# A change to a kernel

A Trainium2 kernel in raw Bass. Each change is traced through the code before it is run; then its result is given, and at the end why.

## The inputs

From the reference program:

~~~python
D_MODEL = 1024
BATCH = 1
SEQ = 512
DEPTH = 1
N_META = 16
EPS = 1e-6
ATT_HEADS = 8
ATT_HEAD_DIM = 64
ATT_WIDTH = ATT_HEADS * ATT_HEAD_DIM
Q_BLOCK = 128
HGRN_HEADS = 8
HGRN_K = 128
HGRN_V = 128
HGRN_KEY_WIDTH = HGRN_HEADS * HGRN_K
HGRN_WIDTH = HGRN_HEADS * HGRN_V
HGRN_CHUNK = 64
N_GROUPS = 4
EXPERTS_PER_GROUP = 8
N_EXPERTS = N_GROUPS * EXPERTS_PER_GROUP
TOP_K = 2
EXPERT_FF = 512
MOE_BLOCK = 128
IN_SIZES = (ATT_WIDTH, ATT_WIDTH, ATT_WIDTH, ATT_HEADS, HGRN_KEY_WIDTH, HGRN_KEY_WIDTH, HGRN_WIDTH, HGRN_WIDTH, D_MODEL, D_MODEL)
IN_WIDTH = sum(IN_SIZES)
D_FF = 2816
FOURIER_GROUPS = 8
FOURIER_GROUP_DIM = 64
D_FOURIER = FOURIER_GROUPS * FOURIER_GROUP_DIM
D_SCONV = 512
SCONV_WIDTH = 3
DN_HEADS = 4
DN_HEAD_DIM = 128
D_DN = DN_HEADS * DN_HEAD_DIM
DN_CONV_WIDTH = 3
CHUNK = 64
N_BRANCH = 3
PROJ_SIZES = (D_FOURIER, 3 * D_SCONV, 3 * D_DN, D_DN, 2 * DN_HEADS, 2 * DN_HEADS, N_BRANCH * D_MODEL)
_drawn_inputs = setup_inputs
def setup_inputs(seed=0):
    out = dict(first_inputs(seed))
    for name, value in second_inputs(seed + 1).items():
        if name != "x":
            out[name + "_2"] = value
    return out
def setup_inputs(seed=0):
    import zlib
    import numpy as np
    out = dict(_drawn_inputs(seed))
    spreads = {}
    factors = {'hgrn_norm_w': 3.416, 'b_router_group': 6.093, 'b_router_expert': 4.662, 'dn_norm_2': 3.91}
    for name, (base, spread) in spreads.items():
        noise = np.random.default_rng([zlib.crc32(name.encode()), seed]).standard_normal(out[name].shape)
        drawn = base * np.exp(spread * noise) if base else spread * noise
        out[name] = jnp.asarray(drawn.astype(out[name].dtype))
    for name, factor in factors.items():
        out[name] = (out[name] * factor).astype(out[name].dtype)
    return out
~~~

## The kernel

This version passes the check below. Parts that the changes do not touch are left out, as marked.

~~~python
from contextlib import ExitStack
import numpy as np
import concourse.bass as bass
from concourse import mybir
F32 = mybir.dt.float32
F32R = mybir.dt.float32r
I32 = mybir.dt.int32
U32 = mybir.dt.uint32
ALU = mybir.AluOpType
ACT = mybir.ActivationFunctionType
AX = mybir.AxisListType.X
MUL, ADD, SUB, MAX = ALU.mult, ALU.add, ALU.subtract, ALU.max
D, NM, S, L = 1024, 16, 512, 528
# ... lines 14 to 33 left out
    at, n = {}, 0
    for name, w in widths.items():
        at[name] = n
# ... lines 37 to 85 left out
    def next(self):
        self.n += 1
        return self.sem
# ... lines 89 to 91 left out
    def at(self, n):
        return self.sem, self.base + n
    def last(self):
        return self.sem, self.base + self.n
class Signals:
    def __init__(self, nc):
        self.nc, self.idle, self.open, self.count = nc, {}, [], 0
    def take(self, engine, name):
        idle = self.idle.setdefault(engine, [])
        if idle:
            sem, base = idle.pop(0)
        else:
            self.count += 1
            sem, base = self.nc.alloc_semaphore(f"{engine}_{name}{self.count}"), 0
        s = Sig(sem, base, engine)
        self.open.append(s)
        return s
    def pe(self, name):
        return self.take("pe", name)
    def dve(self, name):
        return self.take("dve", name)
    def act(self, name):
        return self.take("act", name)
# ... lines 115 to 125 left out
class K:
    def __init__(self, nc, a, out):
        self.nc, self.a, self.out = nc, a, out
        self.P, self.V, self.A, self.G, self.SP = nc.tensor, nc.vector, nc.scalar, nc.gpsimd, nc.sync
        self.sig = Signals(nc)
        self.ps = nc.alloc_psum_tensor("ps", [128, 8, 512], F32).ap()
# ... lines 132 to 142 left out
        self.ident = self.con["id"]
        self.wf, self.wr = sb("wf", [128, 8, 8]), sb("wr", [128, 8, 36])
        self.hT = sb("hT", [128, 8, L])
        self.uT, self.ul = self.both("uT", [128, 8, L])
# ... lines 147 to 153 left out
        at = -(-self.nc.sbuf_base // 32) * 32
        x = st.enter_context(self.nc.sbuf_tensor(name, shape, F32)).ap() if st else self.sb(name, shape)
        return x, self.nc.alloc_sbuf_tensor_at(name + "r", shape, F32R, offset=at).ap()
    def at(self, name, shape, offset, dt=F32):
        return self.nc.alloc_sbuf_tensor_at(name, shape, dt, offset=offset).ap()
    def high(self, st, name):
        self.uh = st.enter_context(self.nc.sbuf_tensor(name, [128, 8, L], F32R)).ap()
    def mm(self, out, lhsT, rhs, start, stop):
        return self.P.matmul(out, lhsT, rhs, start=start, stop=stop, skip_group_check=True)
# ... lines 163 to 171 left out
    def take(self, *banks):
        for value in dict.fromkeys(v for b in banks for v in self.until[b]):
            self.P.wait_ge(*value)
        for b in banks:
            self.until[b] = ()
# ... lines 177 to 193 left out
    def take_back(self, n):
        first = len(self.slots) - n
        self.order = [s for s in self.order if s < first]
        self.idle_landed += [(self.landed[s], self.landings[s]) for s in range(first, first + n)]
    def load(self, src, n, *readers_done):
        s = self.order.pop(0)
        self.order.append(s)
        for value in self.reuse[s]:
            self.SP.wait_ge(*value)
        self.SP.dma_start(self.slots[s][0][:, 0:n], src).then_inc(self.landed[s], 16)
# ... lines 204 to 213 left out
    def join(self, *sigs):
        for eng in (self.P, self.V, self.A, self.G):
            for s in sigs:
                eng.wait_ge(*s.last())
# ... lines 218 to 226 left out
def linear(k, b, w, x, r0, r1, first=None):
    for t in range(len(w)):
        if first:
            k.P.wait_ge(*first.at(t + 1))
# ... lines 231 to 233 left out
def linear3(k, b, w, xh, xl, r0, r1, first=None, at=0):
    wh, wl = w
    n = len(wh)
    for t in range(n):
        if first:
            k.P.wait_ge(*first.at(at + t + 1))
# ... lines 240 to 244 left out
def beside3(k, parts, banks, ws, xh, xl, r0, r1, t):
    ins = []
    k.P.wait_ge(*parts.high.at(t + 1))
# ... lines 248 to 259 left out
class Norm:
# ... lines 261 to 263 left out
        sig = k.sig
        self.square, self.sumsq, self.log, self.root = sig.act("square"), sig.pe("sumsq"), sig.act("log"), sig.act("root")
        self.scaled = sig.dve("scaled")
# ... lines 267 to 294 left out
    def gathered_pe(self):
        k = self.k
        k.take(6, 7)
        k.P.wait_ge(*self.gathered.at(7))
        for j, (c0, c1) in enumerate(split(0, self.n)):
            ins = k.mm(k.ps[:, 6 + j, 0:c1 - c0], k.ones, k.rb[:, c0:c1], True, True)
        ins.then_inc(self.sumsq.next(), 1)
        k.give((6, 7), self.log.at(1))
# ... lines 303 to 312 left out
        k.A.activation(rb, rb, ACT.Exp, scale=-0.5).then_inc(self.root.next(), 1)
    def scale_dve(self, x, w, out, m, *values):
        k = self.k
        after(k.V, *values)
        if m == 0:
            k.V.wait_ge(*self.root.at(1))
        k.V.scalar_tensor_tensor(out=out[:, m, self.r0:L], in0=x[:, m, self.r0:L], scalar=w[m],
                                 in1=k.rb[:, 0:self.n], op0=MUL, op1=MUL).then_inc(self.scaled.next(), 1)
# ... lines 321 to 326 left out
class Entry:
    def __init__(self, k, r0, gains, y, hi, lo, ahead):
        self.k, self.r0, self.n, self.gains, self.W = k, r0, L - r0, gains, ahead
        self.y, self.hi, self.lo = y, hi, lo
        sig = k.sig
# ... lines 332 to 335 left out
    def high_act(self, m, added):
        k, c = self.k, slice(self.r0, L)
        k.A.wait_ge(*added.at(m + 1))
        k.A.activation(self.hi[:, m, c], k.hT[:, m, c], ACT.Copy, scale=self.gains[m]).then_inc(self.parts.high.next(), 1)
    def low_dve(self, m):
        k, c = self.k, slice(self.r0, L)
        k.V.wait_ge(*self.parts.high.at(m + 1))
        k.V.scalar_tensor_tensor(out=self.lo[:, m, c], in0=k.hT[:, m, c], scalar=self.gains[m],
                                 in1=self.hi[:, m, c].bitcast(F32), op0=MUL, op1=SUB).then_inc(self.parts.low.next(), 1)
# ... lines 345 to 372 left out
        k.A.activation(rb, rb, ACT.Exp, scale=-0.5).then_inc(self.root.next(), 1)
class Split:
    def __init__(self, k, name):
        self.k, self.place, self.size, self.before = k, [], [], {}
# ... lines 377 to 389 left out
    def cast_act(self, i):
        if i < len(self.place):
            self.k.A.wait_ge(*self.k.there(self.place[i]))
            self.k.A.copy(self.halves(i)[0], self.part(i)).then_inc(self.cast.next(), 1)
    def rest_dve(self, i):
        if i < len(self.place):
            self.k.V.wait_ge(*self.cast.at(i + 1))
            high, low = self.halves(i)
            self.k.V.tensor_tensor(low, self.part(i), high.bitcast(F32), SUB).then_inc(self.rest.next(), 1)
# ... lines 399 to 403 left out
        self.before[i] = j
# ... lines 405 to 411 left out
class Parts:
    def __init__(self, k, name):
        self.k, self.high, self.low = k, k.sig.act("high" + name), k.sig.dve("low" + name)
    def high_act(self, src, h, *values, scale=1.0):
        after(self.k.A, *values)
        (self.k.A.copy(h, src) if scale == 1.0 else self.k.A.mul(h, src, scale)).then_inc(self.high.next(), 1)
    def low_dve(self, src, h, l, i, *values, scale=1.0):
        V, h = self.k.V, h.bitcast(F32)
        after(V, *values)
        V.wait_ge(*self.high.at(i + 1))
        (V.tensor_tensor(l, src, h, SUB) if scale == 1.0 else V.scalar_tensor_tensor(
            out=l, in0=src, scalar=scale, in1=h, op0=MUL, op1=SUB)).then_inc(self.low.next(), 1)
def setup(k):
# ... lines 425 to 430 left out
    for m in range(4):
        k.SP.dma_start(k.hT[:, 2 * m:2 * m + 2, :], a["hT"][:, 2 * m:2 * m + 2, :]).then_inc(k.ld_h[m].landing(), 16)
# ... lines 433 to 442 left out
    def act(self, W):
        k = self.k
        for m in range(8):
            self.n.square_act(k.hT, m, k.ld_h[m // 2].last())
        W.cast_act(0)
        W.cast_act(1)
        self.n.root_act()
        for m in range(8):
            self.n.high_act(self.parts, m)
    def pe(self):
        for m in range(8):
            self.n.sum_pe(m)
    def dve(self, read, W):
        k = self.k
        W.rest_dve(0)
        W.rest_dve(1)
        for m in range(10):
            if m < 8:
                self.n.scale_dve(k.hT, [k.vec["mix"][:, i:i + 1] for i in range(8)], k.uT, m, k.ld_h[m // 2].last())
            if m >= 2:
                self.n.low_dve(self.parts, m - 2, read.at(m - 1))
class Attention:
# ... lines 465 to 472 left out
        self.prob, self.probT = sb("P", [128, 3, L]), sb("PT", [128, 3, 5, 128])
        self.sm = sb("sm", [128, 3, 4])
        sig = k.sig
# ... lines 476 to 484 left out
        self.W = Split(k, "a")
        k.lend(*k.both("amore", [128, 3, SLOT], st))
        self.bank = {}
# ... lines 488 to 493 left out
    def pe(self):
        k, P = self.k, self.k.P
        P.wait_ge(*k.ld_wf.last())
        self.bank["forget"] = b = k.pair()
        for t in range(8):
            P.wait_ge(*self.norm.scaled.at(t + 1))
            for j, (c0, c1) in enumerate(split(0, L)):
                ins = k.mm(k.ps[0:8, b + j, 0:HF], k.wf[:, t, :], k.uT[:, t, c0:c1], t == 0, t == 7)
            ins.then_inc(self.forget.next(), 1)
        k.give((b, b + 1), self.gate_dve.at(1))
        self.project_pe(0)
        for n in range(len(self.TODO) + 2):
            if n < len(self.TODO):
                if n % 8 == 3 and n < 24:
                    self.project_pe(n // 8 + 1)
                self.score_pe(n)
            if 1 <= n <= len(self.TODO):
                self.turn_pe(n - 1)
            if n >= 2:
                self.value_pe(n - 2)
    def project_pe(self, p):
        k, W = self.k, self.W
# ... lines 516 to 529 left out
        P = k.P
# ... lines 531 to 537 left out
    def score_pe(self, n):
        k, P = self.k, self.k.P
# ... lines 540 to 550 left out
        k.mm(k.ps[:, b + 1, 0:128], k.ident, k.con["tri"], False, True).then_inc(self.score.next(), 1)
        k.give((b, b + 1), self.exp.at(n + 1))
    def turn_pe(self, n):
        k, P = self.k, self.k.P
# ... lines 555 to 562 left out
        k, P = self.k, self.k.P
# ... lines 564 to 576 left out
    def act(self):
        k, A = self.k, self.k.A
# ... lines 579 to 584 left out
        A.activation(f1, f1, ACT.Exp, scale=-1.0).then_inc(g.next(), 1)
        A.wait_ge(*g.last())
        A.activation(f1, f1, ACT.Ln, bias=1.0).then_inc(g.next(), 1)
        self.project_act(0)
        for n in range(len(self.TODO) + 2):
# ... lines 590 to 599 left out
            if 1 <= n <= len(self.TODO):
                m = n - 1
                A.wait_ge(*self.turned.at(m + 1))
                A.copy(self.probT[0:NM, m % 3, 0, :], k.ps[0:NM, self.bank["turn", m] + 1, 0:128]).then_inc(
                    self.turn_act.next(), 1)
            if n >= 2 and (n - 2) % 8 == 7:
                p = (n - 2) // 8
                A.wait_ge(*self.value.at(n - 1))
                A.copy(self.oaT[:, p, :], k.ps[:, 6, :]).then_inc(self.o_out.next(), 1)
    def score_view(self, b, q):
        return self.k.ps[:, b:b + 2, :].rearrange("p a c -> p (a c)")[:, 512 - NM - 128 * q:640]
    def project_act(self, p):
        k, A, i = self.k, self.k.A, p % 2
        W = self.W
# ... lines 614 to 622 left out
        A.copy(two(self.vd), k.wide(self.bank["v", p])).then_inc(self.vd_out.next(), 1)
# ... lines 624 to 626 left out
        A.copy(self.va[0:NM, i, 0, :], k.ps[0:NM, b + 1, 0:128]).then_inc(self.v_out.next(), 1)
    def dve(self):
        k, V = self.k, self.k.V
# ... lines 630 to 669 left out
        k, V, i = self.k, self.k.V, p % 2
# ... lines 671 to 687 left out
        sig = k.sig
        self.prod = sig.pe("bprod")
        self.sigm, self.mixed = sig.act("bsigm"), sig.dve("bmixed")
        self.part, self.chunk, self.bank = {}, {}, {}
    def load(self, W, m):
        k = self.k
        self.W = W
# ... lines 695 to 697 left out
    def pe(self, m, pair):
        k, P = self.k, self.k.P
        wh, wl = self.W.halves_pe(self.part[m])
        self.bank["gate", m] = b = pair()
        for t in range(8):
            for p, (w, x) in enumerate(((wh, k.uh), (wh, k.ul), (wl, k.uh))):
                ins = k.mm(k.ps[:, b, :], w[t], x[:, t, NM:L], t == 0 and p == 0, t == 7 and p == 2)
            if t < 7:
                yield 1
        ins.then_inc(self.W.used.next(), 1)
        k.give((b, b + 1), self.sigm.at(m + 1))
        yield 1
        w = k.chunk(self.chunk[m])
        P.wait_ge(*k.there(self.chunk[m]))
        self.bank["prod", m] = b = pair()
        for t in range(4):
            ins = k.mm(k.ps[:, b, :], w[:, 128 * t:128 * t + 128], self.oaT[:, t, :], t == 0, t == 3)
            if t < 3:
                yield 1
        ins.then_inc(self.prod.next(), 1)
        k.give((b, b + 1), self.mixed.at(m + 1))
    def act(self, m):
        k, A, i = self.k, self.k.A, self.part[m]
        self.W.ahead_act(i)
        for _ in range(7):
            yield 1
        k.table(ACT.Tanh)
        A.wait_ge(*self.W.used.at(i + 1))
        A.activation(self.gt[:, m % 2, :], k.ps[:, self.bank["gate", m], :], ACT.Tanh,
                     scale=0.5).then_inc(self.sigm.next(), 1)
        for _ in range(4):
            yield 1
    def dve(self, m):
        k, V = self.k, self.k.V
        self.W.ahead_dve(self.part[m])
        for _ in range(11):
            yield 1
        V.wait_ge(*self.sigm.at(m + 1))
        V.wait_ge(*self.prod.at(m + 1))
        if m == 0:
            V.wait_ge(*k.spilled.last())
        V.scalar_tensor_tensor(out=k.hT[:, m, NM:L], in0=self.gt[:, m % 2, :], scalar=1.0,
                               in1=k.ps[:, self.bank["prod", m], :], op0=ADD, op1=MUL).then_inc(self.mixed.next(), 1)
# ... lines 741 to 752 left out
class Hgrn:
# ... lines 754 to 764 left out
        sig = k.sig
        self.vd, self.vd_out, self.vturn = k.sq[:, 1, :], sig.act("hvd"), sig.pe("hvturn")
        self.lvl, self.diag = sig.pe("hlevel"), sig.pe("hdiag")
        self.kturn, self.kv, self.o_pe, self.sum = sig.pe("hkturn"), sig.pe("hkv"), sig.pe("ho"), sig.pe("hsum")
# ... lines 769 to 778 left out
        self.W, self.part = W, part
        self.bank = {}
# ... lines 781 to 802 left out
    def pe(self):
        fill = Fill()
        for h in range(10):
            fill.rest += ([self.project_pe(h)] if h < 8 else []) + [self.branch.pe(m, self.pair) for m in BESIDE[h]]
            for n in range(8 if h else 0):
                if h < 9:
                    self.level_pe(h - 1, n)
                fill(STEPS[h][0])
                if h >= 2:
                    self.output_pe(h - 2, n)
                fill(STEPS[h][1])
            fill(1000)
    def product_pe(self, n, h, r0, free):
        k, W = self.k, self.W
        wh, wl = W.halves_pe(self.part[n, h])
        self.bank[n, h] = b = self.pair()
# ... lines 819 to 828 left out
        k, P = self.k, self.k.P
# ... lines 830 to 841 left out
        k, P, i = self.k, self.k.P, h % 2
# ... lines 843 to 866 left out
    def output_pe(self, h, beat):
        k, P, i, i3 = self.k, self.k.P, h % 2, h % 3
# ... lines 869 to 887 left out
        if beat == 6:
            self.bank["sum", h] = b = self.row()
            P.wait_ge(*self.o_sq.at(h + 1))
            k.mm(k.ps[:, b, :], k.ones, k.sq[:, 0, 0:S], True, True).then_inc(self.sum.next(), 1)
            k.give((b,), self.o_log.at(h + 1))
    def act(self):
        A, lbv = self.k.A, self.lbv
        self.k.table(ACT.Exp)
        A.wait_ge(*self.lb.at(3))
        A.activation(lbv[:, 1, :], lbv[:, 1, :], ACT.Exp).then_inc(self.lbe.next(), 1)
        A.activation(lbv[:, 2, :], lbv[:, 2, :], ACT.Exp).then_inc(self.lbe.next(), 1)
        fill = Fill()
        for h in range(10):
            fill.rest += ([self.project_act(h)] if h < 8 else []) + [self.branch.act(m) for m in BESIDE[h]]
            for n in range(8 if h else 0):
                if h == 9 and n in (4, 5):
                    self.ahead.cast_act(n - 4)
                if h < 9:
                    self.level_act(h - 1, n)
                if h >= 2:
                    self.output_act(h - 2, n)
                fill(STEPS[h][0])
                if h < 9 and n == 7:
                    self.turn_act(h - 1)
                fill(STEPS[h][1])
            fill(1000)
# ... lines 914 to 921 left out
    def project_act(self, h):
        k, A, i, i3 = self.k, self.k.A, h % 2, h % 3
# ... lines 924 to 938 left out
        A.copy(two(self.vd), k.wide(self.bank["v", h])).then_inc(self.vd_out.next(), 1)
# ... lines 940 to 946 left out
        A.copy(self.vv[0:NM, i3, 0, :], k.ps[0:NM, b + 1, 0:128]).then_inc(self.v_out.next(), 1)
        yield 1
    def level_act(self, h, n):
        A, i = self.k.A, h % 2
# ... lines 951 to 962 left out
    def turn_act(self, h):
        k, A, i = self.k, self.k.A, h % 2
        A.wait_ge(*self.kturn.at(h + 1))
        A.copy(self.kdt[:, i, 1:5, :].rearrange("p a c -> p (a c)"), k.ps[:, 4, :])
        A.copy(self.kdt[0:NM, i, 0, :], k.ps[0:NM, 5, 0:128]).then_inc(self.kdt_out.next(), 1)
    def output_act(self, h, n):
        k, A, i = self.k, self.k.A, h % 2
# ... lines 970 to 972 left out
        if n == 7:
            k.table(ACT.Ln)
            A.wait_ge(*self.sum.at(h + 1))
# ... lines 976 to 978 left out
            A.activation(rb, k.ps[:, self.bank["sum", h], :], ACT.Ln, bias=k.eps[:, 0:1], scale=1.0 / 128).then_inc(
# ... lines 980 to 983 left out
        k, V = self.k, self.k.V
# ... lines 985 to 1014 left out
        k, V, W, i = self.k, self.k.V, self.W, h % 2
# ... lines 1016 to 1041 left out
        k, V, i = self.k, self.k.V, h % 2
# ... lines 1043 to 1093 left out
        k, V, i, i3 = self.k, self.k.V, h % 2, h % 3
# ... lines 1095 to 1114 left out
class MixOut:
    def __init__(self, k, st, oh, oh_at, gt, nrm, W):
        self.k, self.oh, self.oh_at, self.gt, self.nrm, self.W = k, oh, oh_at, gt, nrm, W
# ... lines 1118 to 1120 left out
        sig = k.sig
# ... lines 1122 to 1125 left out
        self.bank = {}
    def product_pe(self, i, xh, xl, r0, first, free):
        k = self.k
        w = self.W.halves_pe(i)
        self.bank[i] = b = k.pair()
        linear3(k, b, w, tiles(xh, 8), tiles(xl, 8), r0, r0 + S, first).then_inc(self.W.used.next(), 1)
        k.give((b, b + 1), free)
    def pe(self):
        k = self.k
        for m in range(8):
            self.product_pe(2 * m, k.uh, k.ul, NM, None, self.sigm.at(m + 1))
            self.product_pe(2 * m + 1, self.oH, self.oL, 0, None if m else self.po.low, self.gated.at(m + 1))
        for m in range(8):
            self.product_pe(16 + m, k.uh, k.ul, NM, None if m else self.pm.low, self.h_out.at(m + 1))
        k.P.wait_ge(*k.ld_wr.last())
        self.lg_bank = b = k.pair()
        for m in range(0, 4, 2):
            self.logits_pe(m)
        self.nrm.gathered_pe()
        for m in range(4, 8, 2):
            self.logits_pe(m)
        k.give((b, b + 1), self.lg_out.at(2))
# ... lines 1148 to 1159 left out
        k, A, W = self.k, self.k.A, self.W
# ... lines 1161 to 1182 left out
        k, V, W = self.k, self.k.V, self.W
# ... lines 1184 to 1215 left out
def block1(k):
    loads = [k.ld_vec, k.ld_con, k.ld_wf, k.ld_wr]
    with ExitStack() as st:
        k.high(st, "buh")
        oaT = st.enter_context(k.nc.sbuf_tensor("oaT", [128, 4, S], F32)).ap()
        with ExitStack() as st2:
            first = FirstNorm(k)
# ... lines 1223 to 1265 left out
class Route:
    def __init__(self, k, st, mix, nxt):
        self.k, self.mix, self.norm, self.nxt = k, mix, mix.nrm, nxt
# ... lines 1269 to 1282 left out
        self.xT, self.hT = sb("exT", [128, 2, 8, 64]), sb("ehT", [128, 2, 4, 64])
# ... lines 1284 to 1286 left out
        sig = k.sig
# ... lines 1288 to 1292 left out
        self.summed = sig.dve("rsummed")
# ... lines 1294 to 1297 left out
        self.bank = {}
    def pe(self):
        k, P = self.k, self.k.P
# ... lines 1301 to 1318 left out
        P.wait_ge(*self.summed.at(4))
# ... lines 1320 to 1346 left out
        A, ps, b = self.k.A, self.k.ps, self.bank["row", i]
# ... lines 1348 to 1351 left out
    def act(self):
        k, A = self.k, self.k.A
        self.norm.root_act()
        A.wait_ge(*self.tturn.at(1))
        A.copy(self.rt, k.ps[:, self.bank["lturn"] + 1, 0:4]).then_inc(self.rooted.next(), 1)
        A.wait_ge(*self.rooted.at(1))
        self.row_act(0)
        gd = self.g4[:, 2, :]
        k.table(ACT.Exp)
        A.wait_ge(*self.gdiff.at(1))
        A.activation(gd, gd, ACT.Exp).then_inc(self.gexp.next(), 1)
        self.row_act(1)
        self.row_act(2)
        v2 = self.s[:, 5, 0:4]
        A.wait_ge(*self.vdiff.at(1))
        A.activation(v2, v2, ACT.Exp).then_inc(self.vexp.next(), 1)
        self.row_act(3)
# ... lines 1369 to 1375 left out
        V, s, m = self.k.V, self.step, self.s[:, 3, 0:4]
# ... lines 1377 to 1382 left out
    def dve(self):
        k, V, mix, iota = self.k, self.k.V, self.mix, self.k.con["io"]
        for j in range(8):
            V.tensor_scalar(self.row[:, 64 * j:64 * j + 64], iota, 64.0 * j, None, ADD)
        V.tensor_scalar(self.io, iota, -1.0, 64.0, MUL, ADD).then_inc(self.step.next(), 1)
        V.wait_ge(*self.norm.root.at(1))
        for h, lgT in enumerate((self.lgT, self.lgT2)):
            V.wait_ge(*mix.logits.at(7 + h))
            p = slice(64 * h, 64 * h + 36)
            V.tensor_tensor(lgT, k.ps[p, mix.lg_bank, :], k.rb[p, 0:S], MUL).then_inc(self.lg_out.next(), 1)
        self.choose_dve()
        self.place_dve()
    def choose_dve(self):
        k, V, s = self.k, self.k.V, self.step
# ... lines 1397 to 1428 left out
        V.scalar_tensor_tensor(out=ee, in0=oh[:, 0], scalar=-BIG, in1=ee, op0=MUL, op1=ADD).then_inc(s.next(), 1)
# ... lines 1430 to 1446 left out
        V.tensor_copy(self.pre[:, 0, :], e2[:, 0, :]).then_inc(self.summed.next(), 1)
        for i in range(1, 4):
            V.wait_ge(*self.summed.last())
            V.tensor_tensor(self.pre[:, i, :], self.pre[:, i - 1, :], e2[:, i, :], ADD).then_inc(self.summed.next(), 1)
        self.expert_dve()
    def expert_dve(self):
        k, V, s = self.k, self.k.V, self.step
# ... lines 1454 to 1458 left out
    def place_dve(self):
        k, V, s = self.k, self.k.V, self.step
        oh, iota, b = self.oh, k.con["io"], self.bank["rank"]
        f = lambda j: self.s[:, j, :]
        nob, end = self.nb[:, 1, :], self.nb[:, 2, :]
# ... lines 1464 to 1479 left out
        V.tensor_tensor_scan(end, k.ones[:, 0:32], nob, 0.0, MUL, ADD).then_inc(s.next(), 1)
# ... lines 1481 to 1483 left out
        V.tensor_tensor(nob, end, nob, SUB).then_inc(s.next(), 1)
# ... lines 1485 to 1488 left out
        V.scalar_tensor_tensor(out=f(6), in0=f(9), scalar=-64.0, in1=f(6), op0=MUL, op1=ADD).then_inc(s.next(), 1)
# ... lines 1490 to 1496 left out
        V.scalar_tensor_tensor(out=f(11), in0=f(11), scalar=NE - 1.0, in1=f(7), op0=ADD, op1=SUB).then_inc(s.next(), 1)
        V.wait_ge(*s.last())
        V.scalar_tensor_tensor(out=f(10), in0=f(9), scalar=1.0, in1=f(11), op0=ALU.min, op1=MUL).then_inc(s.next(), 1)
# ... lines 1500 to 1524 left out
        V.tensor_copy(self.ov[:, 0:1], end[0:1, 31:32]).then_inc(self.blocks.next(), 1)
class Experts:
    def __init__(self, k, st, route, more, free, nxt, ahead):
        self.nxt, self.ahead = nxt, ahead
# ... lines 1529 to 1532 left out
        self.xT, self.hT, self.ac = route.xT, route.hT, route.ac
# ... lines 1534 to 1538 left out
        sig = k.sig
# ... lines 1540 to 1542 left out
        self.x_out, self.silu, self.y_act, self.high = sig.act("exout"), sig.act("silu"), sig.act("ey"), sig.act("eyhigh")
        self.prod, self.h_out, self.y_dve, self.low = sig.dve("eprod"), sig.dve("ehout"), sig.dve("ey"), sig.dve("eylow")
        self.ones, self.added = sig.dve("eones"), sig.dve("eadded")
# ... lines 1546 to 1566 left out
    def pe(self):
        self.rows_pe(0)
        for e in range(NE + 1):
            if e < NE:
                self.product_pe("in", e, self.xT[:, e % 2], self.chunk_in(e), 4, self.x_out.at(e + 1), self.into,
                                self.steps(e), self.prod.at(e + 1))
                if e == 0:
                    self.nxt.meta_pe()
            else:
                for n in self.steps(e)[0:3]:
                    self.to_pe(n)
            if e + 1 < NE:
                self.rows_pe(e + 1)
            if e:
                self.turn_pe(e - 1)
                for n in self.steps(e)[3:]:
                    self.to_pe(n)
                self.product_pe("out", e - 1, self.hT[:, (e - 1) % 2], self.chunk_out(e - 1), 2, self.h_out.at(e),
                                self.outof, (), self.y_act.at(e), self.y_dve.at(e))
# ... lines 1586 to 1628 left out
    def act(self):
        k, A = self.k, self.k.A
        self.rows_act(0)
        for e in range(NE + 1):
# ... lines 1633 to 1646 left out
            if e:
# ... lines 1648 to 1651 left out
                A.copy(self.yb[q % 2][p:p + 64, 0:512], k.ps[0:64, self.bank("out", e - 1), :]).then_inc(
                    self.y_act.next(), 1)
                if p:
                    A.wait_ge(*self.y_dve.at(e))
                    A.wait_ge(*self.y_act.at(e))
                    A.copy(self.yh[q % 2], self.yb[q % 2]).then_inc(self.high.next(), 1)
    def rows_act(self, e):
        k, A = self.k, self.k.A
# ... lines 1660 to 1662 left out
        A.copy(self.xT[:, e % 2].rearrange("p a c -> p (a c)"), k.ps[:, self.bank("x", e), :]).then_inc(
            self.x_out.next(), 1)
    def dve(self):
        k, V = self.k, self.k.V
        gates, pair = self.route.gates, self.route.pair
        for e in range(NE + 1):
# ... lines 1669 to 1686 left out
            if e:
# ... lines 1688 to 1691 left out
                if p:
                    V.tensor_scalar(self.to[:, q % 2, :], self.route.row, pair[:, q:q + 1], None, ALU.is_equal).then_inc(
                        self.ones.next(), 1)
                    V.wait_ge(*self.high.at(q + 1))
                    V.tensor_tensor(self.yl[q % 2], self.yb[q % 2], self.yh[q % 2].bitcast(F32), SUB).then_inc(
                        self.low.next(), 1)
    def add_dve(self, n):
        k, h = self.k, self.k.hT[:, n % 8, NM:L]
        k.V.wait_ge(*self.comb.at(n + 1))
        if n >= 8:
            k.V.wait_ge(*self.added.at(n - 7))
        k.V.tensor_tensor(h, h, k.ps[:, self.bank("to", n), :], ADD).then_inc(self.added.next(), 1)
# ... lines 1704 to 1717 left out
class Overflow:
    def __init__(self, k, st, route):
# ... lines 1720 to 1723 left out
        self.hT, self.yb = sb("ovhT", [128, 4, 64]), sb("ovy", [64, D])
# ... lines 1725 to 1727 left out
        self.picked, self.moved, self.gated, self.summed = sem("picked"), sem("moved"), sem("gated"), sem("summed")
        self.silu, self.got, self.spread = sem("silu"), sem("got"), sem("spread")
        self.there = [sem(f"weights{c}") for c in range(6)]
    def run(self, count, *before):
        k, nc = self.k, self.k.nc
        with nc.If(count > 0):
            k.join(*before)
            for s in before:
                k.SP.wait_ge(*s.last())
            with nc.Fori(0, NOV) as j:
                with nc.If(j < count):
                    e = k.SP.value_load(self.ov[0:1, bass.ds(j + 1, 1)], min_val=0, max_val=NE - 1)
# ... lines 1740 to 1748 left out
                    for s in (self.turned, self.into, self.outof, self.picked, self.moved, self.gated, self.summed,
# ... lines 1750 to 1752 left out
    def sp(self, e):
        k, SP = self.k, self.k.SP
        for c in range(4):
            SP.dma_start(self.wo[:, c, :], k.a["w_ein"][bass.ds(e, 1), c].rearrange("a p m -> (a p) m")).then_inc(
                self.there[c].landing(), 16)
        for c in range(2):
            SP.wait_ge(*self.into.at(c + 1))
            SP.dma_start(self.wo[:, c, :], k.a["w_eout"][bass.ds(e, 1), c].rearrange("a p m -> (a p) m")).then_inc(
# ... lines 1761 to 1767 left out
    def pe(self):
        k, P = self.k, self.k.P
# ... lines 1770 to 1793 left out
        P.wait_ge(*self.summed.at(2))
# ... lines 1795 to 1797 left out
    def act(self):
        k, A = self.k, self.k.A
        A.wait_ge(*self.into.at(4))
        A.activation(self.hb[:, 0, :], k.ps[0:64, 1, :], ACT.Silu).then_inc(self.silu.next(), 1)
    def dve(self, j):
# ... lines 1803 to 1816 left out
        for c in range(2):
            V.tensor_copy(self.yb[:, 512 * c:512 * c + 512], k.ps[0:64, 4 + c, :]).then_inc(self.summed.next(), 1)
# ... lines 1819 to 1822 left out
        ins.then_inc(self.summed.next(), 1)
class BlockEnd:
    def __init__(self, k):
# ... lines 1826 to 1836 left out
        self.sigs = [self.small, self.gathered, self.scale_h, self.mhigh, self.mlow, self.msum, self.mlog, self.mroot,
                     self.square, self.sumsq, self.log, self.root, self.mean, self.rlog, self.rroot, self.rsum,
                     self.parts.high, self.parts.low, k.ld_m2]
# ... lines 1840 to 1851 left out
    def meta_pe(self):
        k = self.k
        k.take(7)
# ... lines 1855 to 1866 left out
    def act(self, added, W):
        k, A = self.k, self.k.A
        k.table(ACT.Ln)
        A.wait_ge(*self.small.at(6))
        A.copy(k.uh[:, :, 0:NM], self.um).then_inc(self.mhigh.next(), 1)
        for m in range(8):
            A.wait_ge(*added.at(4 * NE - 7 + m))
            A.activation(k.uh[:, m, NM:L], k.hT[:, m, NM:L], ACT.Copy, scale=k.fin[:, 1, m:m + 1]).then_inc(
                self.parts.high.next(), 1)
            if m == 3:
                W.cast_act(3)
            if m >= 3:
                self.square_act(m - 3)
        for m in range(5, 8):
            self.square_act(m)
# ... lines 1882 to 1884 left out
    def dve(self, exp, W):
# ... lines 1886 to 1888 left out
        add = lambda m: exp.add_dve(4 * NE - 8 + m)
# ... lines 1890 to 1898 left out
        W.rest_dve(3)
# ... lines 1900 to 1908 left out
    def low_dve(self, m):
        k = self.k
        k.V.wait_ge(*self.parts.high.at(m + 1))
        k.V.scalar_tensor_tensor(out=self.lo[:, m, NM:L], in0=k.hT[:, m, NM:L], scalar=k.fin[:, 1, m:m + 1],
                                 in1=k.uh[:, m, NM:L].bitcast(F32), op0=MUL, op1=SUB).then_inc(self.parts.low.next(), 1)
    def pe(self, exp):
        self.exp = exp
        for m in range(6):
            exp.to_pe(4 * NE - 8 + m)
# ... lines 1918 to 1922 left out
    def sum_pe(self):
        k = self.k
        k.take(6)
# ... lines 1926 to 1958 left out
def experts(k, mix, free, kept):
    W = Split(k, "f1")
    end = BlockEnd(k)
    with ExitStack() as st:
        route = Route(k, st, mix, end)
        end.constants_dve()
# ... lines 1965 to 1968 left out
        with ExitStack() as st2:
            exp = Experts(k, st2, route, 10, free, end, W)
            k.join(*route.rows)
# ... lines 1972 to 1974 left out
            for eng in (k.P, k.V, k.A, k.G, k.SP):
# ... lines 1976 to 1984 left out
    k.high(k.st, "uh")
    end.pe(exp)
    end.act(exp.added, W)
    end.dve(exp, W)
    k.sig.close(kept + end.sigs + W.sigs + [exp.comb])
    return end, W, [s.last() for s in exp.sigs]
# ... lines 1991 to 1993 left out
class Ffn:
    NT = [8, 8, 6]
    def __init__(self, k, st, name, r0, norm, W, w_fi, w_fo, gain1, nxt, free):
        self.k, self.r0, self.norm, self.w_fi, self.w_fo = k, r0, norm, w_fi, w_fo
        self.gain1, self.nxt = gain1, nxt
# ... lines 1999 to 2002 left out
        self.sg = sb("fsg", [128, 2, L])
        self.W = W
        k.lend(*k.both("fmore" + name, [128, 3, SLOT], st), *free, last=True)
        self.post = Norm(k, r0, True)
        self.ph = Parts(k, "fh")
        self.silu, self.prod = k.sig.act("fsilu"), k.sig.dve("fprod")
# ... lines 2009 to 2014 stand in the diff
        return 24 * g + 2 * j
    def out(self, g, m):
        return 24 * g + 2 * self.NT[g] + m
    def acc(self, b):
# ... lines 2019 to 2021 left out
    def sp(self):
        k, W = self.k, self.W
        for g in range(3):
            for j in range(self.NT[g]):
# ... lines 2026 to 2028 left out
            n = 128 * self.NT[g]
# ... lines 2030 to 2050 left out
    def fourth_pe(self):
# ... lines 2052 to 2063 left out
        for j in (1, 0):
            k.take(b + j)
# ... lines 2066 to 2071 left out
    def pe(self):
# ... lines 2073 to 2076 left out
        for g in range(3):
            nt = self.NT[g]
# ... lines 2079 to 2087 left out
            for m in range(8):
                i = self.out(g, m)
                w = self.W.halves_pe(i)
                self.bank[i] = b = k.pair(4 if g < 2 else 3)
                hs = [(8 * g + x) % 10 for x in range(nt)]
                linear3(k, b, w, [self.hh[:, x, :] for x in hs], [self.hl[:, x, :] for x in hs],
                        r0, L, None if m else self.ph.low, 8 * g).then_inc(self.W.used.next(), 1)
# ... lines 2095 to 2101 stand in the diff
        for g in range(3):
            for j in range(self.NT[g]):
                i, n = self.place(g, j), 8 * g + j
                W.ahead_act(i, 3)
                k.table(ACT.Silu)
                k.A.wait_ge(*self.rooted.at(n + 1))
                s = self.sg[:, n % 2, r0:L]
                k.A.activation(s, s, ACT.Silu).then_inc(self.silu.next(), 1)
                self.ph.high_act(s, self.hh[:, n % 10, r0:L], self.prod.at(n + 1))
            for m in range(8):
# ... lines 2112 to 2114 left out
                if g == 2 and m:
                    self.post.square_act(k.uT, m - 1, self.y.at(16 + m))
                    if nxt and m >= 6:
                        nxt.W.cast_act(m - 6)
        self.post.square_act(k.uT, 7, self.y.at(24))
        if nxt:
            nxt.W.cast_act(2)
        self.post.root_act()
        if nxt:
            for m in range(8):
                nxt.high_act(m, self.added)
# ... lines 2126 to 2131 stand in the diff
        for g in range(3):
            for j in range(self.NT[g]):
                i, n = self.place(g, j), 8 * g + j
                W.ahead_dve(i)
                s = self.sg[:, n % 2, r0:L]
# ... lines 2137 to 2143 left out
                V.wait_ge(*self.silu.at(n + 1))
                V.tensor_tensor(self.row(s), self.acc(self.bank[i + 1]), self.row(s), MUL).then_inc(self.mixed.next(), 1)
                V.wait_ge(*self.mixed.last())
                V.tensor_tensor(self.row(s), self.row(s), rb, MUL).then_inc(self.prod.next(), 1)
# ... lines 2148 to 2153 stand in the diff
                if nxt and g == 2 and m == 7:
                    nxt.W.rest_dve(0)
                V.wait_ge(*W.used.at(i + 1))
                dst, src = self.row(y[:, m, r0:L]), self.acc(self.bank[i])
                if g == 0:
                    V.tensor_copy(dst, src).then_inc(self.y.next(), 1)
                else:
                    V.wait_ge(*self.y.at(8 * g - 7 + m))
                    V.tensor_tensor(dst, src, dst, ADD).then_inc(self.y.next(), 1)
# ... lines 2163 to 2171 stand in the diff
            if nxt and m:
                nxt.low_dve(m - 1)
        if nxt:
            nxt.low_dve(7)
            nxt.W.rest_dve(3)
            for m in range(1, 8):
                nxt.gather_dve(m)
    def add_dve(self, m):
        k, V, r0 = self.k, self.k.V, self.r0
        h = k.hT[:, m, r0:L]
        V.wait_ge(*self.post.scaled.at(m + 1))
        V.scalar_tensor_tensor(out=h, in0=k.uT[:, m, r0:L], scalar=0.5, in1=h, op0=MUL, op1=ADD).then_inc(
            self.added.next(), 1)
# ... lines 2185 to 2191 stand in the diff
def ffn(k, name, r0, norm, W, g1, nxt, kept, free, ahead=None):
    with ExitStack() as st:
        f = Ffn(k, st, name, r0, norm, W, "w_fi" + name, "w_fo" + name, gain(k, g1), nxt, free)
        f.sp()
        if ahead:
            ahead()
        f.pe()
        f.act()
# ... lines 2200 to 2206 stand in the diff
    return f
def conv_dve(V, out, xb, w, step, *values):
    after(V, *values)
    V.tensor_scalar(out, xb[:, 0:L], w[0], None, MUL).then_inc(step.next(), 1)
    V.wait_ge(*step.last())
# ... lines 2212 to 2299 left out
class ConvFourier:
    def __init__(self, k, st, norm, gains, sc, fo, dec):
# ... lines 2302 to 2316 left out
        self.scaled = sig.dve("scaled")
# ... lines 2318 to 2384 left out
    def act(self):
        k, A = self.k, self.k.A
        W = self.W
        for j in range(4):
# ... lines 2389 to 2393 left out
            A.copy(two(self.uf[:, i, 0:L]), k.wide(self.bank[j, 3])).then_inc(self.f_out.next(), 1)
# ... lines 2395 to 2398 left out
            A.copy(two(self.bt[:, i]), k.wide(self.bank[j, 0])).then_inc(self.b_out.next(), 1)
            W.ahead_act(part[1])
            A.wait_ge(*W.used.at(part[1] + 1))
            A.copy(two(self.ct[:, i]), k.wide(self.bank[j, 1])).then_inc(self.c_out.next(), 1)
# ... lines 2403 to 2412 left out
            for m in (2 * j, 2 * j + 1):
                self.parts.high_act(k.uT[:, m, :], k.uh[:, m, :], self.scaled.at(m + 1))
        for j in range(4):
# ... lines 2416 to 2418 left out
            A.copy(self.cq[:, j % 2, :], k.ps[:, self.bank["big", j] + 1, 0:LF]).then_inc(self.q_out.next(), 1)
    def dve(self):
# ... lines 2421 to 2425 left out
        for j in range(4):
# ... lines 2427 to 2470 left out
            for m in (2 * j, 2 * j + 1):
                V.scalar_tensor_tensor(out=k.uT[:, m, :], in0=k.hT[:, m, :], scalar=self.gains[m], in1=rb, op0=MUL,
                                       op1=MUL).then_inc(self.scaled.next(), 1)
                if j:
                    self.parts.low_dve(k.uT[:, m - 2, :], k.uh[:, m - 2, :], k.ul[:, m - 2, :], m - 2)
# ... lines 2476 to 2532 left out
    def pe(self, m, pair):
        k, c = self.k, self.chunk[m]
        yield from self.gate_pe("f", m, pair, self.sigm.at(3 * m + 1))
        yield from self.gate_pe("s", m, pair, self.sigm.at(3 * m + 2))
        w = k.chunk(c)
        k.P.wait_ge(*k.there(c))
        yield from self.out_pe("F", m, tiles(kt(w[:, 0:512], 4), 4), self.fo, 0, pair, self.f_out.at(m + 1))
        yield from self.out_pe("S", m, tiles(kt(w[:, 512:1024], 4), 4), self.sc, NM, pair, self.s_mul.at(m + 1))
        yield from self.gate_pe("d", m, pair, self.sigm.at(3 * m + 3))
# ... lines 2542 to 2602 left out
class DeltaNet:
# ... lines 2604 to 2681 left out
    def at(self, x, d, n):
        return x[:, d, C2 * n:C2 * n + C2]
# ... lines 2684 to 2691 left out
    def pe(self):
        k, P = self.k, self.k.P
        fill = Fill()
        fill.rest.append(self.project_pe(0))
        fill(1000)
        P.wait_ge(*self.lv_there.at(16))
        for h in range(4):
            fill.rest += self.stream(h, self.z_pe, lambda m: self.gates.pe(m, self.beside), self.project_pe)
            self.prepare_pe(h, fill)
            self.decay_pe(h, fill)
            for m in range(1, 7):
                self.invert_pe(h, m, fill)
            for d in range(2):
                self.solve_pe(h, d)
                fill(2)
            for step in range(NC2):
                for d in range(2):
                    self.step_pe(h, step, d, fill)
            self.finish_pe(h, fill)
            fill(1000)
# ... lines 2712 to 2877 left out
    def act(self):
        k, A = self.k, self.k.A
        A.dma_start(self.lv.rearrange("p a b c -> p (a b c)"), k.a["lv2"]).then_inc(self.lv_there.landing(), 16)
        fill = Fill()
        fill.rest.append(self.project_act(0))
        fill(1000)
        for h in range(4):
            fill.rest += self.stream(h, self.z_act, self.gates.act, self.project_act)
            self.prepare_act(h, fill)
            self.decay_act(h, fill)
            for m in range(1, 7):
                self.invert_act(h, m, fill)
            for d in range(2):
                self.solve_act(h, d)
                fill(2)
            for step in range(NC2):
                for d in range(2):
                    self.step_act(h, step, d, fill)
            self.finish_act(h, fill)
            fill(1000)
# ... lines 2898 to 2910 left out
    def row_act(self, n, h, x):
        k, A = self.k, self.k.A
        A.wait_ge(*self.W.used.at(self.weights[n, h] + 1))
        A.copy(two(self.xb[:, x, 1:L + 1]), k.wide(self.bank[n, h])).then_inc(self.x_out.next(), 1)
# ... lines 2915 to 2971 left out
    def prepare_act(self, h, fill):
# ... lines 2973 to 2979 left out
        A.copy(two(self.KK[:, 0, :]), self.row(self.bank["kk", h, 0])).then_inc(self.kk_out.next(), 1)
        fill(4)
    def decay_act(self, h, fill):
# ... lines 2983 to 2993 left out
        for d in range(2):
            fill(5)
            A.wait_ge(*self.turn0.at(2 * h + d + 1))
            A.copy(two(self.T[:, d, :]), self.row(self.bank["t", h, 0, d])).then_inc(self.t_out.next(), 1)
    def invert_act(self, h, m, fill):
        k, A = self.k, self.k.A
        for d in range(2):
# ... lines 3001 to 3004 left out
            A.copy(two(self.P1[:, d, :]), self.row(self.bank["mm1", h, m, d])).then_inc(self.p1_out.next(), 1)
        fill(3)
        for d in range(2 if m < 6 else 0):
# ... lines 3008 to 3010 left out
            A.copy(two(self.T[:, d, :]), self.row(self.bank["t", h, m, d])).then_inc(self.t_out.next(), 1)
    def solve_act(self, h, d):
# ... lines 3013 to 3018 left out
        A.copy(two(self.wT[:, d, :]), k.wide(self.bank["w", h, d])).then_inc(self.w_out.next(), 1)
    def step_act(self, h, step, d, fill):
# ... lines 3021 to 3025 left out
        if step < 3:
            A.wait_ge(*self.o_pe.at(12 * h + 2 * step + d + 1))
            A.copy(self.of[:, C2 * n:C2 * n + C2], k.ps[:, self.bank["o", h, step, d], 0:C2]).then_inc(
# ... lines 3029 to 3220 left out
class MixerEnd:
# ... lines 3222 to 3275 left out
    def act(self):
# ... lines 3277 to 3281 left out
        for m in range(8):
            W.ahead_act(m)
            if m % 2:
                A.wait_ge(*W.used.at(m + 1))
                A.copy(y[:, m, NM:L], k.ps[:, self.bank["o", m], :]).then_inc(self.y_act.next(), 1)
# ... lines 3287 to 3337 left out
    def add_dve(self, m):
        k, V = self.k, self.k.V
        V.wait_ge(*self.post.scaled.at(m + 1))
        if m == 0:
            V.wait_ge(*self.h_back.at(16))
        h = k.hT[:, m, NM:L]
        V.tensor_tensor(h, h, self.gb[:, m, NM:L], ADD).then_inc(self.added.next(), 1)
def mixer(k, norm, nxt, kept):
    with ExitStack() as st:
# ... lines 3347 to 3370 left out
        end = MixerEnd(k, st, dn, gates, net, gain(k, 3), nxt)
# ... lines 3372 to 3455 left out
def program(nc, a, out):
# ... lines 3457 to 3470 left out
    for s in f.sent:
        k.SP.wait_ge(*s.last())
# ... lines 3473 to 3484 left out
~~~

## The check

Each version is built for the chip and then run in the instruction-level simulator with its race detector on. The run must end, and the outputs must be finite and agree with the reference within bounds. A version can fail by a data race, a semaphore race, a deadlock, NaN or inf, wrong values, a read of memory that it has not written, or a refusal by the build. The simulator fills memory that was never written with NaN and refuses most reads of bytes that still belong to an earlier tile.

## Change 1, to the kernel above

~~~diff
--- before.py
+++ after.py
@@ -2009,6 +2009,8 @@
         self.rooted, self.mixed = k.sig.dve("frooted"), k.sig.dve("fmixed")
         self.y, self.added = k.sig.dve("fy"), k.sig.dve("fadded")
         self.sent = [k.sig.dma(f"out{m}") for m in range(8)] if nxt is None else []
+        self.halved, self.joined, self.summed = k.sig.dve("fhalved"), k.sig.pe("fjoined"), k.sig.act("fsummed")
+        self.half = self.sg[:, 0, 0:128]
         self.sigs = [self.added] if nxt is None else [self.added, nxt.parts.low, nxt.gathered, nxt.square]
         self.bank = {}
     def place(self, g, j):
@@ -2095,7 +2097,27 @@
                 k.give((b, b + 1), self.y.at(8 * g + m + 1))
                 if g == 0 and m == 2 and r0 == 0:
                     self.norm.mean_pe()
+        if self.nxt is not None:
+            self.post.gathered_pe()
+            return
+        first = [self.bank[self.out(2, m)] + j for m in (5, 6, 7) for j in range(2)]
+        self.end = [b for b in first if b < 6][0:4]
+        for m in range(3):
+            self.keep_pe(m)
         self.post.gathered_pe()
+        self.keep_pe(3)
+        for m in range(4):
+            k.P.wait_ge(*self.halved.at(1))
+            k.P.wait_ge(*self.post.scaled.at(m + 1))
+            k.mm(k.ps[:, self.end[m], 0:S], self.half, k.uT[:, m, NM:L], False, True).then_inc(self.joined.next(), 1)
+    def keep_pe(self, m):
+        k, b = self.k, self.end[m]
+        k.take(b)
+        k.mm(k.ps[:, b, 0:S], k.ident, k.hT[:, m, NM:L], True, False)
+    def sum_act(self, m):
+        k = self.k
+        k.A.wait_ge(*self.joined.at(m + 1))
+        k.A.copy(k.hT[:, m, NM:L], k.ps[:, self.end[m], 0:S]).then_inc(self.summed.next(), 1)
     def act(self):
         k, r0, W, nxt = self.k, self.r0, self.W, self.nxt
         self.norm.root_act()
@@ -2126,6 +2148,9 @@
                 nxt.square_act(m)
                 if m == 5:
                     nxt.W.cast_act(3)
+        else:
+            for m in range(4):
+                self.sum_act(m)
     def dve(self):
         k, r0, V, W, y, nxt = self.k, self.r0, self.k.V, self.W, self.k.uT, self.nxt
         rb = self.row(k.rb[:, 0:L - r0])
@@ -2148,6 +2173,9 @@
                 self.ph.low_dve(s, self.hh[:, n % 10, r0:L], self.hl[:, n % 10, r0:L], n)
                 if g == 1 and r0 == 0:
                     self.norm.late_dve(j)
+            if nxt is None and g == 2:
+                V.wait_ge(*self.ph.high.at(24))
+                V.tensor_scalar(self.half, k.ident, 0.5, None, MUL).then_inc(self.halved.next(), 1)
             for m in range(8):
                 i = self.out(g, m)
                 W.ahead_dve(i)
@@ -2163,9 +2191,16 @@
                     if g == 2 and m >= 2:
                         self.post.gather_dve(m - 1)
         self.post.gather_dve(7)
-        if nxt:
-            nxt.W.rest_dve(1)
-            nxt.W.rest_dve(2)
+        if nxt is None:
+            for m in range(8):
+                self.post.scale_dve(y, self.gain1, y, m, self.y.at(17 + m))
+                if m == 6:
+                    self.add_dve(4)
+            for m in range(5, 8):
+                self.add_dve(m)
+            return
+        nxt.W.rest_dve(1)
+        nxt.W.rest_dve(2)
         for m in range(8):
             self.post.scale_dve(y, self.gain1, y, m, self.y.at(17 + m))
             self.add_dve(m)
@@ -2185,7 +2220,7 @@
     def out_sp(self):
         k, SP = self.k, self.k.SP
         for m in range(8):
-            SP.wait_ge(*self.added.at(m + 1))
+            SP.wait_ge(*(self.summed.at(m + 1) if m < 4 else self.added.at(m - 3)))
             SP.dma_start(k.out[:, m, :], k.hT[:, m, NM:L]).then_inc(self.sent[m].landing(), 16)
 def gain(k, j):
     return [k.vec["g"][:, 8 * j + i:8 * j + i + 1] for i in range(8)]
@@ -2200,7 +2235,7 @@
         f.dve()
         if nxt is None:
             f.out_sp()
-            k.join(f.added)
+            k.join(f.added, f.summed)
         else:
             k.G.wait_ge(*f.y.last())
     k.sig.close(kept + f.sent + (nxt.sigs + nxt.W.sigs if nxt else []))
~~~

### Trace

1. The diff in order.
- `Ffn.__init__`: new signals `halved` (dve), `joined` (pe), `summed` (act). `self.half` is `sg[:, 0, 0:128]`, F32, 128x128.
- `Ffn.pe`: with `nxt` the old ending stays. Otherwise four banks `self.end` are picked, and `keep_pe` puts ident x `hT[m]` in them (start True). After `gathered_pe` the half x `uT[m]` product is added (start False), incrementing `joined`.
- `sum_act`: ACT copies the bank into `hT[:, m, NM:L]` and increments `summed`.
- `Ffn.act`: without `nxt`, four `sum_act` calls follow `root_act`.
- `Ffn.dve`, after the j loop of g = 2: a wait on `ph.high.at(24)`, then `half = 0.5 * ident`, incrementing `halved`.
- `Ffn.dve` ending: eight `scale_dve`, with `add_dve` only for m = 4 to 7.
- `out_sp`: `summed.at(m + 1)` for m < 4, `added.at(m - 3)` otherwise.
- `ffn`: the join also covers `summed`.

2. New signals. In the FFN with `nxt` they are taken and never incremented, so their count stays 0 and nothing waits on them. In the last FFN `joined` reaches 4, `summed` 4 and `halved` 1. The body of `close` and the total number of semaphores are not printed. Nothing shown makes three more a fault.

3. Bank choice. For g = 2 the code calls `k.pair(3)`, whose body is left out; three pairs below bank 6 fit the `take(6, 7)` of `gathered_pe`. Outputs m = 5, 6, 7 would then hold three different pairs, and `end` is the two banks of m = 5 and the two of m = 6. `give((b, b + 1), self.y.at(8 * g + m + 1))` leaves y.at(22) and y.at(23) on them. `keep_pe` calls `k.take(b)`, so PE waits until DVE has read the old product. No cycle starts there by itself: the products for all eight outputs are queued before the first `keep_pe`.

4. Accumulation across `gathered_pe`. Could its start=True clear the bits of the held banks? It writes banks 6 and up (6 + j), while `end` is filtered to b < 6. The Trainium skill's PSUM page says a first matmul clears the bits of its own 2 KiB bank only, so the kept `hT` survives. The second matmul adds 0.5 * `uT`, since half is diagonal. Each output is 512 fp32, exactly one bank. Both operands are F32 in SBUF.

5. Order of the PE reads. `joined` matmul m waits `scaled.at(m + 1)`; `scale_dve` with m = 0 to 7 makes that the right tile. `sum_act(m)` waits `joined.at(m + 1)`, which also lies after both PE reads of that tile's operands. Adjacent tiles use different banks, so an ACT read and the next PE write do not share a bank.

6. Output counts. `add_dve` runs for 4, 5, 6, 7, giving `added` 1, 2, 3, 4. `out_sp` for m = 4 waits 1, for m = 7 waits 4. For m = 0 to 3 it waits `summed` 1 to 4. These agree. `add_dve(4)` waits `scaled.at(5)`, already issued by m = 6.

7. Reuse of `sg` slot 0. Who last reads it before `half` is written? `NT = [8, 8, 6]`, so n = 8 * g + j runs 0..7, 8..15, 16..21. First trip: n = 0, slot 0. Middle trip: n = 12, slot 0. Last trips: n = 20 uses slot 0 and n = 21 uses slot 1. ACT reads s in `self.ph.high_act(s, ...)`, and DVE reads it in `self.ph.low_dve(..., n)`, which waits `high.at(n + 1)`, at most high.at(22). So the last slot 0 reader on ACT is already finished by the time DVE has passed n = 20, DVE's own read of slot 0 at n = 20 is covered by its wait on `mixed.last()` at n = 21, and the data hazard closes.

8. The added wait itself. `V.wait_ge(*self.ph.high.at(24))` asks for base + 24. How many increments does `high` receive? `Parts.high_act` ends in `.then_inc(self.high.next(), 1)`, and `Ffn.act` calls it once per (g, j): 8 + 8 + 6 = 22. After n = 21 the value is base + 22.

9. Could two more come from somewhere? `ph` is created by this FFN as `Parts(k, "fh")`. The indices of `low_dve` (n with high.at(n + 1)) and of `linear3` (`self.ph.low`, 8 * g, reaching low.at(22) for nt = 6) leave no room for extra increments between the trips. After n = 21, ACT enters the m loop of g = 2. Its lines 2112 to 2114 are left out, but the printed remainder increments `square` and the like, not `ph.high`. It then reaches `self.post.square_act(k.uT, m - 1, self.y.at(16 + m))`, which at m = 1 needs y.at(17).

10. Does y.at(17) come? The DVE increment for g = 2, m = 0 lies after the new wait in program order. DVE is stuck at high = 22 < 24, so y stays at 16. ACT stops at y.at(17), so even an increment placed later in its stream could not arrive. PE stops too: its first `keep_pe` take needs y.at(22), if the bank reuse through `pair(3)` has not stopped it sooner. SP then waits for `summed` for ever. The constant 24 matches the number of y results (8 x 3), as in `self.y.at(24)`, but not the 22 hidden tiles.

11. Condition of the wait: `nxt is None and g == 2`, which is the last FFN, whose `sent` signals and `out_sp` exist only in that case. It is executed on every run, with no data dependence.

12. Weighing. The bank, accumulation, `hT` and output-count questions close on the printed waits. The wait for 24 on a signal incremented 22 times is certain on every schedule and comes before any output DMA is released. The forecast is that DVE halts in the last FFN and the run stops in a deadlock.

Verdict before the run: it deadlocks (chance of passing: 3 in 100).

### Result

The version deadlocked.

~~~text
DeadlockException: Deadlock detected!
simulate(): machine quiescent with 11 timeline(s) still parked — deadlock:
  The program has branches, so an instruction said to be still to come may never run.
  Core 0: DVE is stuck at I-24784 (TensorScalarPtr, kernel.py:2178): act_casth41 (Sem147) is 103 and must be >= 105. Everything found on this core that adds to it has run; ACT I-24380 (TensorCopy, kernel.py:417) is the last in program order.
  Core 0: SP is stuck at I-24867 (DMACopy, kernel.py:2224): act_o26 (Sem129) is 40 and must be >= 41. ACT I-24421 (TensorCopy, kernel.py:2120) would add 1, but comes 20 instructions after I-24387, where ACT is stuck; 3 more instructions would add to it.
  Core 0: PL is stuck at I-24889 (EventSemaphore, just after kernel.py:3285): dve_eprod80 (Sem193) is 90 and must be >= 94. DVE I-24857 (TensorScalarPtr, kernel.py:2218) would add 1, but comes 44 instructions after I-24784, where DVE is stuck; 3 more instructions would add to it.
  Core 0: PE is stuck at I
~~~

## Trying a fix

Steps 7 and 8 found this fault. The DVE line's Sem147, 103 against 105, is `ph.high.at(24)` on base 81, two past the 22 hidden tiles; the SP and PL lines wait behind it, and PE's line is cut. The repair must ask for 22.

~~~diff
--- before.py
+++ after.py
@@ -2175,5 +2175,5 @@
                     self.norm.late_dve(j)
             if nxt is None and g == 2:
-                V.wait_ge(*self.ph.high.at(24))
+                V.wait_ge(*self.ph.high.at(22))
                 V.tensor_scalar(self.half, k.ident, 0.5, None, MUL).then_inc(self.halved.next(), 1)
             for m in range(8):
~~~

ACT raises `high` 22 times without needing `halved`, so DVE passes, writes `half` after the last slot 0 read on ACT, and goes on to `y`. No signal, count or buffer is added. What remains is whatever the halt hid: the banks that the left-out `pair(3)` hands out, the two-step accumulation and the `summed` outputs now run for the first time. Their printed waits agree, so a pass is likely. Chance of passing: 88 in 100.

The patched version passed the check.

The pass confirms that 22 lets DVE go on, that the outputs agree with the reference within the bounds, and that the check finds no fault in the banks or the two-step sums; the patched version was not run on a chip. The patch cures the fault and gives up no part of the change. "The repair must ask for 22" is too strong: by the printed order the wait could also go, since `low_dve` for n = 21 already waits `high.at(22)` on DVE. No run tested that.

## Why change 1 failed

The deciding rule comes from the code's arithmetic: a wait passes only if increments that do not themselves depend on that wait can bring its signal to the value asked for. Before the change every printed wait on `ph.high` used its own tile's index, n + 1, so none could pass the count. A chip would hang too; the Trainium skill's page on debugging hangs names unsatisfiable semaphore waits as a usual cause. The chip was not run.

The trace in hindsight. The forecast of a deadlock was right. Step 8 decided it with the trip numbers of step 7, which itself only closed the reuse of slot 0 and found no fault. Step 9 looked for further increments, and steps 9 and 10 followed the consequence. Step 3 rested on the left-out body of `pair(3)`, and step 2 on the left-out `close`. Step 9 passed over left-out lines; the message settles that no further increment of `high` was due, since it reports every adder found as run. Where exactly ACT stops, put at y.at(17) in steps 9 and 10, stays likely only: the message gives I-24387 without its wait. The conclusions of steps 3 to 6 on banks, accumulation, read order and output counts agree with the pass of the patched version, which keeps those lines.

To carry over. For any wait, count through the loop bounds the increments that its signal can receive without that wait having passed. Here the group sizes are unequal, 8, 8 and 6, so a literal 24, three full groups, is two too many.
